# A change to a kernel

A Trainium2 kernel in raw Bass. Each change is traced through the code before it is run; then its result is given, and at the end why.

## The inputs

From the reference program:

~~~python
D_MODEL = 2048
BATCH = 1
SEQ = 256
DEPTH = 1
DEC_BATCH = 8
DEC_SEQ = 8
PAST_LEN = 2048
PAGE_SIZE = 128
SSM_WIDTH = 1024
SSM_GROUP_SIZE = 16
SSM_GROUPS = SSM_WIDTH // SSM_GROUP_SIZE
SSM_STATE = 64
DT_MIN = 0.001
DT_MAX = 0.1
HEAD_DIM = 128
HEADS_PER_GROUP = 4
WINDOWS = (128, 512, 2048)
DILATIONS = (1, 4, 16)
N_DIL_GROUPS = len(WINDOWS)
N_ATTN_HEADS = N_DIL_GROUPS * HEADS_PER_GROUP
QKV_WIDTH = N_ATTN_HEADS * HEAD_DIM
ATTN_OUT_WIDTH = HEADS_PER_GROUP * HEAD_DIM
ATTN_Q_BLOCK = 128
IN_SPLITS = (SSM_WIDTH, SSM_WIDTH + QKV_WIDTH, SSM_WIDTH + 2 * QKV_WIDTH,
             SSM_WIDTH + 3 * QKV_WIDTH, SSM_WIDTH + 3 * QKV_WIDTH + D_MODEL)
IN_WIDTH = SSM_WIDTH + 3 * QKV_WIDTH + 2 * D_MODEL
PEER_HEADS = 8
PEER_N_KEYS = 128
PEER_EXPERTS = PEER_N_KEYS ** 2
PEER_TOPK = 16
PEER_HALF_DIM = 128
PEER_QUERY_DIM = 2 * PEER_HALF_DIM
PEER_TOKEN_BLOCK = 128
DEEPNORM_ALPHA = (2.0 * DEPTH) ** 0.25
DEEPNORM_BETA = (8.0 * DEPTH) ** -0.25
LN_EPS = 1e-5
~~~

The reference program's inputs, by name, type and shape:

~~~text
x_prompt: float32 [1, 256, 2048]
x_sample: float32 [8, 8, 2048]
cache_kv_w128: float32 [8, 128, 2, 4, 128]
cache_kv_w512: float32 [8, 512, 2, 4, 128]
cache_kv_w2048: float32 [8, 2048, 2, 4, 128]
state_ssm: float32 [8, 64, 64, 2]
w_in: float32 [2048, 9728]
ssm_log_dt: float32 [64]
ssm_a_re: float32 [64, 64]
ssm_a_im: float32 [64, 64]
ssm_b_re: float32 [64, 64, 16]
ssm_b_im: float32 [64, 64, 16]
ssm_c_re: float32 [64, 16, 64]
ssm_c_im: float32 [64, 16, 64]
ssm_d: float32 [1024]
ssm_w_glu: float32 [1024, 1024]
w_branch_ssm: float32 [1024, 2048]
w_branch_attn: float32 [512, 2048]
w_out: float32 [2048, 2048]
ln1_g: float32 [2048]
ln1_b: float32 [2048]
peer_w_q: float32 [2048, 2048]
peer_sub_keys_1: float32 [128, 128]
peer_sub_keys_2: float32 [128, 128]
peer_u: float32 [16384, 2048]
peer_v: float32 [16384, 2048]
ln2_g: float32 [2048]
ln2_b: float32 [2048]
~~~

## The kernel

This version passes the check below. Parts that the changes do not touch are left out, as marked.

~~~python
from contextlib import ExitStack, contextmanager
import numpy as np
import concourse.bass as bass
from concourse import mybir
F32 = mybir.dt.float32
I32 = mybir.dt.int32
U32 = mybir.dt.uint32
ALU = mybir.AluOpType
ACT = mybir.ActivationFunctionType
AX = mybir.AxisListType
P = 128
D = 2048
KT = D // P
SEQ = 256
NB, NS = 8, 8
SAMPLE = NB * NS
T = SEQ + SAMPLE
PT = SEQ // P
TOK_TILES = [(0, P), (1, P), (2, SAMPLE)]
WS = 1024
QUADS = WS // P
STILES = 64 * 64 // P
PER_QUAD = STILES // QUADS
NFIN = 1 + NB
HD = 128
NG, NJ = 3, 4
WINDOWS, DILS = (128, 512, 2048), (1, 4, 16)
NHEAD = NG * NJ
QKV_TILES = 3 * NHEAD
CLASSES = (1, 4, NS)
CBLK = sum(CLASSES)
CSLOTS = 2
FAR = 1.0e30
PH, PK, PTOP = 8, 128, 16
EXPERTS = PH * PTOP
TILE_HEADS = (PH, PH, PH // 2)
CHUNK = 4
URING, VRING = 4, 8
ALPHA = 2.0 ** 0.25
EPS = 1e-5
NEG = -3.0e38
ROUND = 1.5 * 2.0 ** 23
TWO_PI_HI = 6.28125
TWO_PI_LO = 2.0 * float(np.pi) - TWO_PI_HI
PI_SAFE = 3.1415925
RING = 4
WSLOT = KT * P
PER_HEAD = 3 * NG
N_PRE = 4
N_SSM = N_PRE + 2 * QUADS
FILL = 8
O_FILL = N_PRE + QUADS
N_X = QUADS + QKV_TILES
N_GLU = N_X + QUADS // 2
N_MERGE = N_GLU + 3 * KT
N_OUT = N_MERGE + KT
N_ALL = N_OUT + KT
assert N_SSM + (NJ - 1) * FILL == N_X
class Chain:
    def __init__(self, eng, sem):
        self.eng, self.sem, self.done, self.base, self.i, self.per = eng, sem, 0, 0, None, 0
    def link(self, ins):
        self.done += 1
        ins.then_inc(self.sem, 1)
        if self.i is None:
            self.eng.wait_ge(self.sem, self.done)
        else:
            self.eng.wait_ge(self.sem, self.i * self.per + self.done)
    @contextmanager
    def loop(self, steps, per):
        base = self.done
        with self.eng.Fori(0, steps) as i:
            self.i, self.per = i, per
            yield i
        assert self.done - base == per, (self.done - base, per)
        self.i, self.done = None, base + steps * per
class Region:
    def __init__(self, arena, lo, hi):
        self.arena, self.at, self.hi = arena, lo, hi
    def take(self, *shape):
        n = int(np.prod(shape))
        lo = self.at
        self.at += n + n % 2
        assert self.at <= self.hi, (self.at, self.hi, shape)
        v = self.arena[:, lo:lo + n]
        if len(shape) > 1:
            c = "abcd"[:len(shape)]
            v = v.rearrange(f"p ({' '.join(c)}) -> p {' '.join(c)}", **dict(zip(c[1:], shape[1:])))
        return v
def spread(ap, dim, n):
    shape = list(ap.shape)
    return ap.unsqueeze(dim).to_broadcast(shape[:dim] + [n] + shape[dim:])
def layer_kernel(nc, A, O):
    with ExitStack() as ctx:
        COLS = 53200
        arena = ctx.enter_context(nc.sbuf_tensor("arena", [P, COLS], F32))
        ps = ctx.enter_context(nc.psum_tensor("ps", [P, 8, 512], F32))
        def sem(name):
            return ctx.enter_context(nc.semaphore(name))
        r = Region(arena, 0, COLS)
        xT = r.take(KT, T)
        ring = r.take(RING, WSLOT)
        ident = r.take(P)
        lo_qkv = r.at
        qkv = r.take(QKV_TILES, T)
        lo_g = r.at
        gT = r.take(QUADS, T)
        lo_a = r.at
        r = Region(arena, lo_a, COLS)
        rot = r.take(2, STILES, SEQ)
        hi_rot = r.at
        mag = r.take(STILES)
        fre = r.take(STILES)
        fim = r.take(STILES)
        h0m = r.take(STILES, 2, NB)
        rotx = r.take(2, 2, T)
        magx = r.take(2, T)
# ... lines 118 to 121 left out
        gw = r.take(2, T)
        hs = r.take(2, 2, T)
        hi_m = r.at
        uq = r.take(T)
        ypre = r.take(T)
        braw = r.take(2, P)
        craw = r.take(2, P)
        bbq = r.take(2, P)
        btq = r.take(2, P)
        ccq = r.take(2, P)
        dskip = r.take(QUADS)
# ... lines 133 to 219 left out
        wsem = [sem(f"weights_{k}") for k in range(RING)]
        used = sem("tile_multiplied")
        evac = sem("tile_evacuated")
# ... lines 223 to 230 left out
        bb_ready, bt_done, bt_ready = sem("b_scaled"), sem("b_transposed"), sem("b_staged")
        cc_ready = sem("c_staged")
        bu_ready, bu_free = sem("bu_ready"), sem("bu_free")
        rotx_ready, magx_ready = sem("rotx_ready"), sem("magx_ready")
        h_ready, y_done, fin_done = sem("h_ready"), sem("y_done"), sem("final_copied")
        ypre_ready, g_ready = sem("ypre_ready"), sem("gelu_ready")
# ... lines 237 to 267 left out
        def hold(eng):
            eng.sem_inc(passed, 1)
        def slot(k):
            return ring[:, k, :].rearrange("p (k m) -> p k m", m=P)
        block = ctx.enter_context(nc.Block())
        @block.sync
        def _(sp):
            def load(k, src, cols=WSLOT):
                sp.dma_start(ring[:, k, 0:cols], src).then_inc(wsem[k], 16)
            def w(n, k=None):
                load(n % RING, A["w"][n])
            for c in range(4):
                sp.dma_start(xT[:, 4 * c:4 * c + 4, :], A["xT"][:, 4 * c:4 * c + 4, :]).then_inc(x_in[c], 16)
                if c == 0:
                    w(0)
# ... lines 283 to 286 left out
                w(n)
            sp.dma_start(braw, A["ssm_b"][0]).then_inc(b_in, 16)
            sp.dma_start(craw, A["ssm_c"][0]).then_inc(c_in, 16)
            with sp.Fori(0, QUADS // 2) as i:
                for k in range(RING):
                    sp.wait_ge(used, i * RING + (k + 1))
                    load(k, A["w"][i * RING + (N_PRE + k)])
                    if k % 2 == 1:
                        q = i * 2 + k // 2
                        sp.wait_ge(bb_ready, q + 1)
                        sp.dma_start(braw, A["ssm_b"][q + 1]).then_inc(b_in, 16)
                        sp.wait_ge(cc_ready, q + 1)
                        sp.dma_start(craw, A["ssm_c"][q + 1]).then_inc(c_in, 16)
            for n in range(N_SSM, N_SSM + RING - 1):
                sp.wait_ge(used, n - RING + 1)
                w(n)
            sp.wait_ge(fin_done, STILES + 2)
            sp.dma_start(O["ssm"], fin).then_inc(stored, 16)
            sp.wait_ge(g_ready, QUADS + 1)
            for dst, name in ((dist, "dist"), (slopes, "slopes")):
                sp.dma_start(dst, A[name]).then_inc(att_in, 16)
            sp.dma_start(dist_c[0:SAMPLE], A["dist_c"]).then_inc(att_in, 16)
            sp.dma_start(dist_n[0:SAMPLE], A["dist_n"]).then_inc(att_in, 16)
            def caches(j, bs, name, buf, sems, used_):
                for b in bs:
                    sp.wait_ge(used_, j * NB + (b + 1))
                    sp.dma_start(buf[:, b % CSLOTS], A[name][j * NB + b]).then_inc(sems[b % CSLOTS], 16)
            def keys(j, *bs):
                caches(j, bs, "k_cache", kc, kcs, k_used)
            def values(j, *bs):
                caches(j, bs, "v_cache", vc, vcs, v_used)
            def fill(j, x):
                sp.wait_ge(used, j * FILL + (N_SSM + x - RING + 1))
                load(x % RING, A["w"][j * FILL + (N_SSM + x)])
            with sp.Fori(0, NJ - 1) as j:
                keys(j, 0, 1)
                values(j, 0, 1)
                fill(j, 3)
                keys(j, 2, 3)
                fill(j, 4)
                keys(j, 4, 5)
                fill(j, 5)
                keys(j, 6, 7)
                fill(j, 6)
                values(j, 2, 3)
                fill(j, 7)
                values(j, 4, 5)
                fill(j, 8)
                values(j, 6, 7)
                fill(j, 9)
                fill(j, 10)
            j = NJ - 1
            keys(j, 0, 1)
            values(j, 0, 1)
            fill(j, 3)
            keys(j, 2, 3, 4, 5)
            fill(j, 4)
            keys(j, 6, 7)
            values(j, 2, 3)
            fill(j, 5)
            values(j, 4, 5)
            fill(j, 6)
            values(j, 6, 7)
            fill(j, 7)
            sp.wait_ge(evac, N_X)
            for j in range(NJ):
                sp.dma_start(O["kv"][:, 2 * NG * j:2 * NG * (j + 1), :],
                             qkv[:, PER_HEAD * j + NG:PER_HEAD * (j + 1), :]).then_inc(stored, 16)
            assert (N_MERGE - N_GLU - RING) % (2 * RING) == RING and 3 * KT % RING == 0
            with sp.Fori(0, (N_MERGE - N_GLU - RING) // RING) as i:
                for k in range(RING):
                    sp.wait_ge(used, i * RING + (N_GLU + k + 1))
                    load(k, A["w"][i * RING + (N_GLU + RING + k)])
            sp.wait_ge(o_ready, NJ + 1)
# ... lines 361 to 386 left out
        def _(pe):
# ... lines 388 to 390 left out
            def matmuls(out, lhs, rhs, n, skip=False):
                for k in range(n):
                    ins = pe.matmul(out, lhs(k), rhs(k), start=(k == 0), stop=(k == n - 1))
                return ins
            def project(k, bank):
                return matmuls(ps[:, bank, 0:T], lambda t: slot(k)[:, t, :], lambda t: xT[:, t, :], KT)
            for n in range(N_PRE):
                pe.wait_ge(wsem[n], 16)
                if n >= 2:
                    pe.wait_ge(evac, n - 1)
                for t in range(KT):
                    if n == 0 and t % 4 == 0:
                        pe.wait_ge(x_in[t // 4], 16)
                    ins = pe.matmul(ps[:, n % 2, 0:T], slot(n)[:, t, :], xT[:, t, :], start=(t == 0), stop=(t == KT - 1))
                ins.then_inc(used, 1)
            def tile(i, k):
                pe.wait_ge(wsem[k], i * 16 + 32)
                pe.wait_ge(evac, i * RING + (N_PRE + k - 1))
                project(k, k % 2).then_inc(used, 1)
            def b_u(i, j):
                pe.wait_ge(bu_free, i * PER_QUAD + (j + 1))
                lo = 32 * j
                for part in range(2):
                    ins = pe.matmul(ps[:, 2 + 2 * (j % 2) + part, 0:T], btq[lo:lo + 32, part, :],
                                    uq[lo:lo + 32, :], start=True, stop=True)
                ins.then_inc(bu_ready, 1)
            def c_h(i, j):
                lo = 32 * j
                pe.wait_ge(h_ready, i * PER_QUAD + (j + 3))
                for part in range(2):
                    ins = pe.matmul(ps[lo:lo + 32, 6, 0:T], ccq[:, part, lo:lo + 32], hs[:, j % 2, part, :],
                                    start=(part == 0), stop=(part == 1))
                ins.then_inc(y_done, 1)
            with pe.Fori(0, QUADS // 2) as i:
                for k in (0, 2):
                    q = i * 2 + k // 2
                    tile(i, k)
                    pe.wait_ge(bb_ready, q + 1)
                    pe.wait_ge(bt_ready, q + 1)
                    for part in range(2):
                        ins = pe.transpose(ps[:, 7, part * P:part * P + P], bbq[:, part, :], ident)
                    ins.then_inc(bt_done, 1)
                    pe.wait_ge(bt_ready, q + 2)
                    pe.wait_ge(evac, q * 2 + (N_PRE + 1))
                    b_u(q, 0)
                    b_u(q, 1)
                    tile(i, k + 1)
                    pe.wait_ge(cc_ready, q + 1)
                    pe.wait_ge(ypre_ready, q + 1)
                    c_h(q, 0)
                    b_u(q, 2)
                    c_h(q, 1)
                    b_u(q, 3)
                    c_h(q, 2)
                    c_h(q, 3)
            def heads_tile(j, f):
                pe.wait_ge(wsem[f % RING], j * (16 * FILL // RING) + 16 * ((N_SSM + f) // RING + 1))
                pe.wait_ge(evac, j * FILL + (N_SSM + f))
                project(f % RING, 7).then_inc(used, 1)
            def gate_tile(j, m):
                k = (N_X + m // 2) % RING
                if m % 2 == 0:
                    pe.wait_ge(wsem[k], 16 * ((N_X + m // 2) // RING + 1))
                if m == 0:
                    pe.wait_ge(g_ready, QUADS + 1)
                    pe.wait_ge(evac, N_X)
                else:
                    pe.wait_ge(sig_ready, m)
                s = slot(k)[:, (m % 2) * QUADS:(m % 2 + 1) * QUADS, :]
                matmuls(ps[:, 7, 0:T], lambda t: s[:, t, :], lambda t: gT[:, t, :],
                        QUADS).then_inc(used if m % 2 else glu_done, 1)
# ... lines 462 to 545 left out
                    if b % 2 == 1:
                        between(j, NB // 2 + b // 2)
            with pe.Fori(0, NJ - 1) as j:
                attention(j, heads_tile)
            attention(NJ - 1, gate_tile)
            def merge_tile(i, k):
                p = 4 * (k % 2)
                def at(t):
                    n = 3 * k + t
                    pe.wait_ge(wsem[n % RING], i * (3 * 16) + 16 * (N_GLU // RING + n // RING + 1))
                    return slot(n % RING)
                s = at(0)
                pe.wait_ge(merged, i * 4 + (k + 1))
                matmuls(ps[:, p, 0:T], lambda t: s[:, t, :], lambda t: xT[:, t, :], KT).then_inc(used, 1)
                s = at(1)
                matmuls(ps[:, p + 1, 0:T], lambda t: s[:, t, :], lambda t: xT[:, t, :], KT).then_inc(used, 1)
                s = at(2)
                matmuls(ps[:, p + 2, 0:T], lambda t: s[:, t, :], lambda t: so[:, t, :], QUADS)
                matmuls(ps[:, p + 3, 0:T], lambda t: s[:, QUADS + t, :], lambda t: qkv[:, PER_HEAD * t, :],
                        NJ).then_inc(used, 1)
# ... lines 566 to 599 left out
            def subkey_scores(i, k):
                p = k % 2
                pe.wait_ge(qh_ready, i * RING + (k + 3))
                pe.wait_ge(sx_ready, i * RING + (k + 1))
                for a, rows in TOK_TILES:
                    ins = pe.matmul(ps[0:rows, 2 + p, a * PK:(a + 1) * PK], qh[:, p, a * P:a * P + rows],
                                    k12[:, p, :], start=(a == 0), stop=(a == 2), skip_group_check=True)
                ins.then_inc(psc_done, 1)
# ... lines 608 to 641 left out
        def _(act):
# ... lines 643 to 651 left out
            def evacuate(dst, bank):
                act.activation(dst, ps[:, bank, 0:T], ACT.Copy).then_inc(evac, 1)
            for n in range(N_PRE):
                act.wait_ge(used, n + 1)
                evacuate(qkv[:, n, :], n % 2)
            def mag_row(i, j):
                act.wait_ge(h_ready, i * PER_QUAD + (j + 1))
                hold(act)
                act.activation(magx[:, j % 2, :], mask, ACT.Copy,
                               scale=mag[:, bass.ds(i * PER_QUAD + j, 1)]).then_inc(magx_ready, 1)
            act.wait_ge(su_act, 1)
            with act.Fori(0, QUADS // 2) as i:
                for k in (0, 2):
                    q = i * 2 + k // 2
                    act.wait_ge(used, q * 2 + (N_PRE + 1))
                    act.wait_ge(bu_ready, q * PER_QUAD + 1)
                    act.wait_ge(ypre_ready, q + 1)
                    evacuate(uq, 0)
                    mag_row(q, 0)
                    mag_row(q, 1)
                    act.wait_ge(bt_done, q + 2)
                    act.activation(btq, ps[:, 7, 0:2 * P].rearrange("p (a b) -> p a b", a=2),
                                   ACT.Copy).then_inc(bt_ready, 1)
                    act.wait_ge(c_in, q * 16 + 16)
                    act.wait_ge(y_done, q * PER_QUAD + 2)
                    act.activation(ccq[:, 0, :], craw[:, 0, :], ACT.Copy)
                    act.activation(ccq[:, 1, :], craw[:, 1, :], ACT.Copy, scale=-1.0).then_inc(cc_ready, 1)
                    act.wait_ge(used, q * 2 + (N_PRE + 2))
                    hold(act)
                    evacuate(qkv[:, i * 2 + (N_PRE + k // 2), :], 1)
                    mag_row(q, 2)
                    mag_row(q, 3)
                    act.wait_ge(ypre_ready, q + 2)
                    hold(act)
                    act.activation(gT[:, i * 2 + k // 2, :], ypre, ACT.Gelu_apprx_tanh).then_inc(g_ready, 1)
            def heads_tile(j, f):
                act.wait_ge(used, j * FILL + (N_SSM + f + 1))
                hold(act)
                evacuate(qkv[:, j * FILL + (O_FILL + f), :], 7)
            def gate_tile(j, m):
                if m % 2 == 0:
                    act.wait_ge(glu_done, m // 2 + 1)
                else:
                    act.wait_ge(used, N_X + m // 2 + 1)
                if m >= 2:
                    act.wait_ge(so_ready, m - 1)
                act.activation(sig[:, m % 2, :], ps[:, 7, 0:T], ACT.Sigmoid).then_inc(sig_ready, 1)
            def attention(j, between):
                act.wait_ge(evac, j * PER_HEAD + (2 * PER_HEAD - 1))
                act.wait_ge(k_used, j * NB + 2)
                hold(act)
                act.activation(qs, qkv[:, bass.ds(j * PER_HEAD, NG), :], ACT.Copy, scale=HD ** -0.5).then_inc(qs_ready, 1)
                act.wait_ge(vt_done, j + 2)
                act.activation(vtok.rearrange("p a g d -> p a (g d)"), ps[:, 0:PT, 0:NG * P], ACT.Copy)
                act.activation(vnew[0:SAMPLE], ps[0:SAMPLE, 2, 0:NG * P].rearrange("p (g d) -> p g d", g=NG),
                               ACT.Copy).then_inc(vt_ready, 1)
                def exp(w, s, rows):
                    act.wait_ge(mx, j * 3 + (w + 1))
                    act.activation(s, s, ACT.Exp, bias=st[0:rows, w, 0:1], accum_out=st[0:rows, w, 1:2]).then_inc(ex, 1)
                exp(0, s0, P)
                exp(1, s1, P)
                for f in range(3):
                    between(j, f)
                exp(2, scn[0:SAMPLE], SAMPLE)
                between(j, 3)
                act.wait_ge(pt_done, j * 3 + 2)
                act.activation(pt0, ps[:, 3, 0:NG * P].rearrange("p (g d) -> p g d", g=NG), ACT.Copy).then_inc(pt_ready, 1)
                act.wait_ge(pt_done, j * 3 + 3)
                act.activation(pt1[:, 0:4, :], ps[:, 4, :].rearrange("p (g d) -> p g d", g=4), ACT.Copy)
                act.activation(pt1[:, 4:6, :], ps[:, 2, 0:2 * P].rearrange("p (g d) -> p g d", g=2),
                               ACT.Copy).then_inc(pt_ready, 1)
                act.wait_ge(pt_done, j * 3 + 4)
                blocks_ = ps[:, 1, 0:2 * NG * SAMPLE].rearrange("p (g d) -> p g d", g=2 * NG)
                act.activation(ptc, blocks_[:, 0:NG, :], ACT.Copy)
                act.activation(ptn[0:SAMPLE], blocks_[0:SAMPLE, NG:2 * NG, :], ACT.Copy).then_inc(pt_ready, 1)
                for f in range(4, FILL):
                    between(j, f)
                act.wait_ge(v_used, j * NB + (NB + 2))
                hold(act)
                act.activation(qkv[:, bass.ds(j * PER_HEAD, 1), :], ps[:, 0:1, 0:T], ACT.Copy).then_inc(o_ready, 1)
            with act.Fori(0, NJ - 1) as j:
                attention(j, heads_tile)
            attention(NJ - 1, gate_tile)
            with act.Fori(0, KT // 4) as i:
                for k in range(4):
                    act.wait_ge(used, i * 12 + (N_GLU + 3 * k + 2))
                    act.wait_ge(merged, i * 4 + (k + 1))
                    b0 = 4 * (k % 2)
# ... lines 740 to 767 left out
            def gate_exp(a):
                act.wait_ge(gd_ready, a + 1)
                g = gate[:, a, 0:TILE_HEADS[a] * PTOP]
                act.activation(g, g, ACT.Exp).then_inc(ge_ready, 1)
            def chunk_gelu(a, h, c):
                act.wait_ge(u_used, h * PTOP + (a * EXPERTS + CHUNK * (c + 1) + URING))
                act.activation(gel[:, c % 2, :], act_[:, c % 2, :],
                               ACT.Gelu_apprx_tanh).then_inc(gelu_ready, 1)
            def norm_sqrt(a, rows):
                act.wait_ge(l2_sq, a + 1)
                act.activation(lnr[0:rows, 1:2], lnr[0:rows, 0:1], ACT.Sqrt).then_inc(rs_ready, 1)
# ... lines 779 to 791 left out
        def _(pool):
# ... lines 793 to 795 left out
            def rotation(i, j):
                pool.wait_ge(h_ready, i * PER_QUAD + (j + 1))
                hold(pool)
                s = i * PER_QUAD + j
                dst = rotx[:, j % 2]
                pool.tensor_copy(dst[:, :, 0:SEQ], rot[:, :, s, :])
                pool.tensor_copy(dst[:, :, SEQ:T].rearrange("p c (b l) -> p c b l", b=NB),
                                 spread(rot[:, :, s, 0:NS], 2, NB)).then_inc(rotx_ready, 1)
            def keep_final(i, j):
                pool.wait_ge(h_ready, i * PER_QUAD + (j + 3))
                hold(pool)
                pool.tensor_copy(fin[:, i * PER_QUAD + j], hs[:, j % 2, :, SEQ - 1:T:NS]).then_inc(fin_done, 1)
            with pool.Fori(0, QUADS) as i:
# ... lines 809 to 815 left out
                keep_final(i, 3)
            pool.wait_ge(fin_done, STILES + 2)
            chain.link(pool.memset(arena[:, lo_qz:hi_qz], 0.0))
            with pool.Fori(0, NJ) as j:
                pool.wait_ge(evac, j * PER_HEAD + (2 * PER_HEAD - 1))
                pool.wait_ge(vt_done, j + 1)
                hold(pool)
                pool.tensor_copy(vs, qkv[:, bass.ds(j * PER_HEAD + 2 * NG, NG), :]).then_inc(vs_ready, 1)
                pool.wait_ge(qs_ready, j + 1)
                pool.wait_ge(k_used, j * NB + 2)
# ... lines 826 to 834 left out
            def gather(table, half, s, buf, used_, sems, h, n):
                pool.wait_ge(used_, h * PTOP + (n + 1))
                hold(pool)
                off = bass.IndirectOffsetOnAxis(half[:, n % 8:n % 8 + 1], 0)
                pool.indirect_dma_start(buf[s], None, A[table], off).then_inc(sems[s], 16)
# ... lines 840 to 851 left out
        def _(dve):
# ... lines 853 to 857 left out
            TT, TS, STT = dve.tensor_tensor, dve.tensor_scalar, dve.scalar_tensor_tensor
# ... lines 859 to 865 left out
            link(TS(s_r, s_r, PI_SAFE, -PI_SAFE, ALU.min, ALU.max))
            link(STT(s_p, s_r, -1.0, s_r, ALU.mult, ALU.max))
            TS(s_p, s_p, -1.0, float(np.pi) / 2, ALU.mult, ALU.add).then_inc(su_arg, 1)
            link(TT(s_den, s_are, s_are, ALU.mult))
            link(TT(s_q, s_aim, s_aim, ALU.mult))
            link(TT(s_den, s_den, s_q, ALU.add))
            link(dve.reciprocal(s_den, s_den))
# ... lines 873 to 903 left out
            def states(i, j):
                p = j % 2
                s = i * PER_QUAD + j
                bu = ps[:, 2 + 2 * p:4 + 2 * p, 0:T]
                cos, sin = spread(rotx[:, p, 0, :], 1, 2), spread(rotx[:, p, 1, :], 1, 2)
                dve.wait_ge(bu_ready, i * PER_QUAD + (j + 2))
                dve.wait_ge(rotx_ready, i * PER_QUAD + (j + 1))
                dve.wait_ge(h_ready, i * PER_QUAD + (j + 2))
                TT(m1, bu, cos, ALU.mult)
                TT(m2, bu, sin, ALU.mult).then_inc(bu_free, 1)
                dve.wait_ge(bu_free, i * PER_QUAD + (j + 3))
                TT(gw[:, 0, :], m1[:, 0, :], m2[:, 1, :], ALU.add)
                link(TT(gw[:, 1, :], m1[:, 1, :], m2[:, 0, :], ALU.subtract))
                starts = gw[:, :, SEQ:T:NS]
                link(TT(starts, starts, h0m[:, s], ALU.add))
                dve.wait_ge(magx_ready, i * PER_QUAD + (j + 1))
                for c in range(2):
                    ins = dve.tensor_tensor_scan(m1[:, c, :], magx[:, p, :], gw[:, c, :], 0.0, ALU.mult, ALU.add)
                link(ins)
                TT(m2, m1, cos, ALU.mult)
                link(TT(gw, m1, sin, ALU.mult))
                dve.wait_ge(y_done, i * PER_QUAD + (j + 1))
                dve.wait_ge(fin_done, i * PER_QUAD + (j + 1))
                TT(hs[:, p, 0, :], m2[:, 0, :], gw[:, 1, :], ALU.subtract)
                TT(hs[:, p, 1, :], m2[:, 1, :], gw[:, 0, :], ALU.add).then_inc(h_ready, 1)
            def quad_states(i, q):
                quad = bass.ds(q * PER_QUAD, PER_QUAD)
                br = braw.rearrange("p c (j k) -> p c j k", j=PER_QUAD)
                t1 = m1[:, :, 0:P].rearrange("p c (j k) -> p c j k", j=PER_QUAD)
                t2 = m2[:, :, 0:P].rearrange("p c (j k) -> p c j k", j=PER_QUAD)
                dve.wait_ge(b_in, q * 16 + 16)
                dve.wait_ge(h_ready, q * PER_QUAD + 2)
                TT(t1, br, spread(spread(fre[:, quad], 2, 32), 1, 2), ALU.mult)
                link(TT(t2, br, spread(spread(fim[:, quad], 2, 32), 1, 2), ALU.mult))
                dve.wait_ge(bt_done, q + 1)
                TT(bbq[:, 0, :], m1[:, 0, 0:P], m2[:, 1, 0:P], ALU.subtract)
                TT(bbq[:, 1, :], m1[:, 1, 0:P], m2[:, 0, 0:P], ALU.add).then_inc(bb_ready, 1)
                dve.wait_ge(bb_ready, q + 1)
                for j in range(PER_QUAD):
                    states(q, j)
                dve.wait_ge(y_done, q * PER_QUAD + (PER_QUAD + 2))
                dve.wait_ge(g_ready, q + 1)
                STT(ypre, uq, dskip[:, bass.ds(q, 1)], ps[:, 6, 0:T], ALU.mult, ALU.add).then_inc(ypre_ready, 1)
            with chain.loop(QUADS // 2, 2 * (1 + 4 * PER_QUAD)) as i:
                quad_states(i, i * 2)
                quad_states(i, i * 2 + 1)
            dve.wait_ge(att_in, 4 * 16)
            def gate_product(m):
                dve.wait_ge(sig_ready, m + 1)
                TT(so[:, m, :], gT[:, m, :], sig[:, m % 2, :], ALU.mult).then_inc(so_ready, 1)
            def attention(j, products):
                link(dve.tensor_copy(nsl, slopes[:, j, :]))
                def negative_max(w, s, rows):
                    dve.tensor_reduce(st[0:rows, w, 0:1], s, AX.XY if len(s.shape) == 3 else AX.X, ALU.max,
                                      negate=True).then_inc(mx, 1)
                def normalise(w, s, rows):
                    dve.wait_ge(ex, j * 3 + (w + 1))
                    link(dve.reciprocal(st[0:rows, w, 2:3], st[0:rows, w, 1:2]))
                    TS(s, s, st[0:rows, w, 2:3], None, ALU.mult).then_inc(p_ready, 1)
                dve.wait_ge(sc0_done, j + 1)
                dve.wait_ge(pt_done, j * 3 + 1)
                for g in range(NG):
                    ins = STT(s0[:, g, :], dist[:, g, P:SEQ], nsl[:, g:g + 1], ps[:, 3, g * P:(g + 1) * P],
                              ALU.mult, ALU.add)
                link(ins)
                negative_max(0, s0, P)
                dve.wait_ge(sc1_done, j + 1)
                for g in range(NG):
                    ins = STT(s1[:, g, :], dist[:, g, :], nsl[:, g:g + 1],
                              ps[:, 4 + g // 2, (g % 2) * SEQ:(g % 2 + 1) * SEQ], ALU.mult, ALU.add)
                link(ins)
                negative_max(1, s1, P)
                normalise(0, s0, P)
                normalise(1, s1, P)
                for m in products[:3]:
                    gate_product(m)
                dve.wait_ge(k_used, j * NB + (NB + 2))
                R = SAMPLE
                for g in range(NG):
                    STT(sc[0:R, g, :], dist_c[0:R, g, :], nsl[0:R, g:g + 1], ps[0:R, 6, g * P:(g + 1) * P],
                        ALU.mult, ALU.add)
                    ins = STT(sn[0:R, g, :], dist_n[0:R, g, :], nsl[0:R, g:g + 1], ps[0:R, 5, SEQ + g * R:SEQ + (g + 1) * R],
                              ALU.mult, ALU.add)
                link(ins)
                negative_max(2, scn[0:R], R)
                for m in products[3:4]:
                    gate_product(m)
                normalise(2, scn[0:R], R)
                for m in products[4:]:
                    gate_product(m)
# ... lines 994 to 1062 left out
            TOPK_LINKS = 14
            def gates(a):
                dve.sem_inc(gd_ready, 1)
                dve.wait_ge(ge_ready, a + 1)
                heads = TILE_HEADS[a]
                gv = gate[:, a, 0:heads * PTOP].rearrange("p (h k) -> p h k", h=heads)
                gs = gsum[:, 0:heads]
                link(dve.tensor_reduce(gs, gv, AX.X, ALU.add))
                link(dve.reciprocal(gs, gs))
                link(TT(gv, gv, spread(gs, 2, PTOP), ALU.mult))
# ... lines 1073 to 1076 left out
            CHUNKS = PTOP // CHUNK
            def dot(a, h, c, k):
                dve.wait_ge(usem[k], h * (16 * CHUNKS) + 16 * (a * (EXPERTS // URING) + c + 1))
                dve.tensor_tensor_reduce(ub[k], ub[k], htok[:, a, :], 1.0, 0.0, ALU.mult,
                                         ALU.add, act_[:, c % 2, k:k + 1]).then_inc(u_used, 1)
            def weights(a, h, c):
                dve.wait_ge(gelu_ready, h * CHUNKS + (a * (EXPERTS // CHUNK) + c + 1))
                link(TT(wgt[:, c % 2, :], gel[:, c % 2, :], gate[:, a, bass.ds(h * PTOP + c * CHUNK, CHUNK)],
                        ALU.mult))
            def diagonal(a, h, c, k):
                dve.wait_ge(v_used2, h * PTOP + (a * EXPERTS + c * CHUNK + k + 1 + VRING - CHUNK))
                n = P if a < PT else SAMPLE
                TS(diag[:, k, 0:n], (ident if a < PT else pairs)[:, 0:n], wgt[:, c % 2, k:k + 1], None,
                   ALU.mult).then_inc(dg_ready, 1)
# ... lines 1091 to 1103 left out
            def second_norm(a, rows):
                R = slice(0, rows)
# ... lines 1106 to 1145 left out
def tiles_of(w, k, n):
    K, N = w.shape
    assert K == k * P
    return np.ascontiguousarray(w.reshape(k, P, N // n, n).transpose(2, 1, 0, 3))
def constants():
# ... lines 1151 to 1170 left out
    return {
        "ident": np.eye(P, dtype=f), "ones": np.full((P, P), 1.0 / D, f), "mask": mask.astype(f),
        "iota": np.tile(np.arange(PTOP, dtype=f), (P, 1)),
        "slopes": np.tile(slopes.reshape(NG, NJ).T.astype(f)[None], (P, 1, 1)),
        "dist": dist.astype(f), "dist_c": dist_c.astype(f), "dist_n": dist_n.astype(f),
    }
def lay_out(x):
# ... lines 1178 to 1181 left out
    u, heads, gs, ga = w[:QUADS], w[QUADS:QUADS + QKV_TILES], w[N_X:N_X + KT], w[N_X + KT:]
    heads = heads.reshape(3, NG, NJ, *heads.shape[1:]).swapaxes(1, 2).swapaxes(0, 1)
    heads = heads.reshape(QKV_TILES, *heads.shape[3:])
    order = list(heads[:N_PRE])
    for q in range(QUADS):
        order += [u[q], heads[N_PRE + q]]
    order += list(heads[O_FILL:])
    glu = tiles_of(x["ssm_w_glu"], QUADS, P).reshape(QUADS // 2, 2, P, QUADS * P).swapaxes(1, 2)
    bs, ba = tiles_of(x["w_branch_ssm"], QUADS, P), tiles_of(x["w_branch_attn"], NJ, P)
# ... lines 1191 to 1196 left out
    def states(a):
        return np.moveaxis(a.reshape(STILES, P, *a.shape[2:]), 1, 0)
# ... lines 1199 to 1202 left out
    def blocks(re, im):
        both = np.stack([re, im], axis=2).reshape(QUADS, PER_QUAD, 2, 64, 2, 16)
        o = np.zeros((QUADS + 1, 2, 64, 2, PER_QUAD, 2, 16), np.float32)
        for half in range(2):
            o[:QUADS, half, :, :, :, half] = both[:, :, half].transpose(0, 2, 3, 1, 4)
        return o.reshape(QUADS + 1, P, 2, P)
# ... lines 1209 to 1218 left out
    out["ln2"] = np.stack([np.tile(x["ln2_g"], (P, 1)), np.tile(x["ln2_b"], (P, 1))])
# ... lines 1220 to 1222 left out
OUTS = {"y": (T, D), "kv": (P, 2 * NHEAD, T), "ssm": (P, STILES, 2, NFIN)}
def kernel(**inputs):
# ... lines 1225 to 1228 left out
    A = {k: nc.dram_tensor(f"in_{k}", v.shape, F32, kind="ExternalInput").ap() for k, v in arrays.items()}
    O = {k: nc.dram_tensor(f"out_{k}", s, F32, kind="ExternalOutput").ap() for k, s in OUTS.items()}
# ... lines 1231 to 1239 left out
~~~

## The check

Each version is built for the chip and then run in the instruction-level simulator with its race detector on. The run must end, and the outputs must be finite and agree with the reference within bounds. A version can fail by a data race, a semaphore race, a deadlock, NaN or inf, wrong values, a read of memory that it has not written, or a refusal by the build. The simulator fills memory that was never written with NaN and refuses most reads of bytes that still belong to an earlier tile. The race detector takes semaphore waits and drains, with what follows from them, as order. Queue order serves between TensorE's matmuls and transposes, except in the row-tile case below; on another engine it does not order a compute instruction's write after an earlier compute instruction's read, whatever the distance. It also counts as data races, when nothing orders them, two engines on one PSUM bank and 32-partition quadrant, reads included; two matmuls from different row tiles of one tiling mode into one bank and quadrant; and two Pool instructions in which different Q7 cores both read or both write the same 16 partitions, the cores being counted from each operand's start partition. A wait on an engine's compute instruction covers its earlier compute instructions. Most reads of SBUF or PSUM bytes last written under another tensor's name are refused, padding included.

## Change 1, to the kernel above

~~~diff
--- before.py
+++ after.py
@@ -46,10 +46,11 @@
 RING = 4
 WSLOT = KT * P
 PER_HEAD = 3 * NG
-N_PRE = 4
-N_SSM = N_PRE + 2 * QUADS
-FILL = 8
-O_FILL = N_PRE + QUADS
+N_PRE = 8
+N_SSM = N_PRE + 3 * QUADS
+BODY = 4
+FILL = 4
+O_FILL = N_PRE + 2 * QUADS
 N_X = QUADS + QKV_TILES
 N_GLU = N_X + QUADS // 2
 N_MERGE = N_GLU + 3 * KT
@@ -110,8 +111,8 @@
         rot = r.take(2, STILES, SEQ)
         hi_rot = r.at
         mag = r.take(STILES)
-        fre = r.take(STILES)
-        fim = r.take(STILES)
+        fre_z, fim_z = (r.take(STILES + PER_QUAD) for _ in range(2))
+        fre, fim = fre_z[:, 0:STILES], fim_z[:, 0:STILES]
         h0m = r.take(STILES, 2, NB)
         rotx = r.take(2, 2, T)
         magx = r.take(2, T)
@@ -122,7 +123,7 @@
         gw = r.take(2, T)
         hs = r.take(2, 2, T)
         hi_m = r.at
-        uq = r.take(T)
+        uq = r.take(2, T)
         ypre = r.take(T)
         braw = r.take(2, P)
         craw = r.take(2, P)
@@ -287,12 +288,15 @@
                 w(n)
             sp.dma_start(braw, A["ssm_b"][0]).then_inc(b_in, 16)
             sp.dma_start(craw, A["ssm_c"][0]).then_inc(c_in, 16)
-            with sp.Fori(0, QUADS // 2) as i:
-                for k in range(RING):
-                    sp.wait_ge(used, i * RING + (k + 1))
-                    load(k, A["w"][i * RING + (N_PRE + k)])
-                    if k % 2 == 1:
-                        q = i * 2 + k // 2
+            for n in range(RING, N_PRE):
+                sp.wait_ge(used, n - RING + 1)
+                w(n)
+            with sp.Fori(0, QUADS // BODY) as i:
+                for k in range(3 * BODY):
+                    q = i * BODY + k // 3
+                    sp.wait_ge(used, i * (3 * BODY) + (N_PRE - RING + k + 1))
+                    load(k % RING, A["w"][i * (3 * BODY) + (N_PRE + k)])
+                    if k % 3 == 2:
                         sp.wait_ge(bb_ready, q + 1)
                         sp.dma_start(braw, A["ssm_b"][q + 1]).then_inc(b_in, 16)
                         sp.wait_ge(cc_ready, q + 1)
@@ -318,36 +322,19 @@
             def fill(j, x):
                 sp.wait_ge(used, j * FILL + (N_SSM + x - RING + 1))
                 load(x % RING, A["w"][j * FILL + (N_SSM + x)])
-            with sp.Fori(0, NJ - 1) as j:
+            with sp.Fori(0, NJ) as j:
                 keys(j, 0, 1)
                 values(j, 0, 1)
                 fill(j, 3)
-                keys(j, 2, 3)
+                keys(j, 2, 3, 4, 5)
                 fill(j, 4)
-                keys(j, 4, 5)
+                keys(j, 6, 7)
+                values(j, 2, 3)
                 fill(j, 5)
-                keys(j, 6, 7)
+                values(j, 4, 5)
                 fill(j, 6)
-                values(j, 2, 3)
-                fill(j, 7)
-                values(j, 4, 5)
-                fill(j, 8)
                 values(j, 6, 7)
-                fill(j, 9)
-                fill(j, 10)
-            j = NJ - 1
-            keys(j, 0, 1)
-            values(j, 0, 1)
-            fill(j, 3)
-            keys(j, 2, 3, 4, 5)
-            fill(j, 4)
-            keys(j, 6, 7)
-            values(j, 2, 3)
-            fill(j, 5)
-            values(j, 4, 5)
-            fill(j, 6)
-            values(j, 6, 7)
-            fill(j, 7)
+            fill(NJ - 1, 7)
             sp.wait_ge(evac, N_X)
             for j in range(NJ):
                 sp.dma_start(O["kv"][:, 2 * NG * j:2 * NG * (j + 1), :],
@@ -395,58 +382,69 @@
             def project(k, bank):
                 return matmuls(ps[:, bank, 0:T], lambda t: slot(k)[:, t, :], lambda t: xT[:, t, :], KT)
             for n in range(N_PRE):
-                pe.wait_ge(wsem[n], 16)
+                pe.wait_ge(wsem[n % RING], 16 * (n // RING + 1))
                 if n >= 2:
                     pe.wait_ge(evac, n - 1)
                 for t in range(KT):
                     if n == 0 and t % 4 == 0:
                         pe.wait_ge(x_in[t // 4], 16)
-                    ins = pe.matmul(ps[:, n % 2, 0:T], slot(n)[:, t, :], xT[:, t, :], start=(t == 0), stop=(t == KT - 1))
+                    ins = pe.matmul(ps[:, n % 2, 0:T], slot(n % RING)[:, t, :], xT[:, t, :], start=(t == 0),
+                                    stop=(t == KT - 1))
                 ins.then_inc(used, 1)
             def tile(i, k):
-                pe.wait_ge(wsem[k], i * 16 + 32)
-                pe.wait_ge(evac, i * RING + (N_PRE + k - 1))
-                project(k, k % 2).then_inc(used, 1)
-            def b_u(i, j):
-                pe.wait_ge(bu_free, i * PER_QUAD + (j + 1))
+                pe.wait_ge(wsem[k % RING], i * (3 * BODY // RING * 16) + 16 * ((N_PRE + k) // RING + 1))
+                pe.wait_ge(evac, i * (3 * BODY) + (N_PRE + k - 1))
+                project(k % RING, k % 2).then_inc(used, 1)
+            def b_transposed(q):
+                pe.wait_ge(bb_ready, q + 1)
+                pe.wait_ge(bt_ready, q + 1)
+                for part in range(2):
+                    ins = pe.transpose(ps[:, 7, part * P:part * P + P], bbq[:, part, :], ident)
+                ins.then_inc(bt_done, 1)
+            def b_u(q, j, u):
+                pe.wait_ge(bu_free, q * PER_QUAD + (j + 1))
                 lo = 32 * j
                 for part in range(2):
                     ins = pe.matmul(ps[:, 2 + 2 * (j % 2) + part, 0:T], btq[lo:lo + 32, part, :],
-                                    uq[lo:lo + 32, :], start=True, stop=True)
+                                    u[lo:lo + 32, :], start=True, stop=True)
                 ins.then_inc(bu_ready, 1)
-            def c_h(i, j):
+            def c_h(q, j):
                 lo = 32 * j
-                pe.wait_ge(h_ready, i * PER_QUAD + (j + 3))
+                pe.wait_ge(h_ready, q * PER_QUAD + (j + 3))
                 for part in range(2):
                     ins = pe.matmul(ps[lo:lo + 32, 6, 0:T], ccq[:, part, lo:lo + 32], hs[:, j % 2, part, :],
                                     start=(part == 0), stop=(part == 1))
                 ins.then_inc(y_done, 1)
-            with pe.Fori(0, QUADS // 2) as i:
-                for k in (0, 2):
-                    q = i * 2 + k // 2
-                    tile(i, k)
-                    pe.wait_ge(bb_ready, q + 1)
-                    pe.wait_ge(bt_ready, q + 1)
-                    for part in range(2):
-                        ins = pe.transpose(ps[:, 7, part * P:part * P + P], bbq[:, part, :], ident)
-                    ins.then_inc(bt_done, 1)
+            b_transposed(0)
+            with pe.Fori(0, QUADS // BODY) as i:
+                tile(i, 0)
+                for k in range(BODY):
+                    q = i * BODY + k
+                    u = uq[:, k % 2]
                     pe.wait_ge(bt_ready, q + 2)
-                    pe.wait_ge(evac, q * 2 + (N_PRE + 1))
-                    b_u(q, 0)
-                    b_u(q, 1)
-                    tile(i, k + 1)
+                    pe.wait_ge(evac, q * 3 + (N_PRE + 1))
+                    b_u(q, 0, u)
+                    b_u(q, 1, u)
+                    tile(i, 3 * k + 1)
                     pe.wait_ge(cc_ready, q + 1)
                     pe.wait_ge(ypre_ready, q + 1)
                     c_h(q, 0)
-                    b_u(q, 2)
+                    b_u(q, 2, u)
                     c_h(q, 1)
-                    b_u(q, 3)
+                    b_u(q, 3, u)
+                    tile(i, 3 * k + 2)
                     c_h(q, 2)
+                    b_transposed(q + 1)
+                    if k < BODY - 1:
+                        tile(i, 3 * k + 3)
                     c_h(q, 3)
             def heads_tile(j, f):
                 pe.wait_ge(wsem[f % RING], j * (16 * FILL // RING) + 16 * ((N_SSM + f) // RING + 1))
                 pe.wait_ge(evac, j * FILL + (N_SSM + f))
                 project(f % RING, 7).then_inc(used, 1)
+            def fill_tile(j, x):
+                if x % 2 == 1:
+                    heads_tile(j, x // 2)
             def gate_tile(j, m):
                 k = (N_X + m // 2) % RING
                 if m % 2 == 0:
@@ -546,7 +544,7 @@
                     if b % 2 == 1:
                         between(j, NB // 2 + b // 2)
             with pe.Fori(0, NJ - 1) as j:
-                attention(j, heads_tile)
+                attention(j, fill_tile)
             attention(NJ - 1, gate_tile)
             def merge_tile(i, k):
                 p = 4 * (k % 2)
@@ -659,35 +657,49 @@
                 hold(act)
                 act.activation(magx[:, j % 2, :], mask, ACT.Copy,
                                scale=mag[:, bass.ds(i * PER_QUAD + j, 1)]).then_inc(magx_ready, 1)
+            def stage_b(q):
+                act.wait_ge(bt_done, q + 2)
+                act.wait_ge(bu_ready, q * PER_QUAD + 1)
+                act.activation(btq, ps[:, 7, 0:2 * P].rearrange("p (a b) -> p a b", a=2),
+                               ACT.Copy).then_inc(bt_ready, 1)
+            def stage_u(q, k):
+                act.wait_ge(used, q * 3 + (N_PRE + 1))
+                act.wait_ge(ypre_ready, q + (0 if k else 1))
+                hold(act)
+                evacuate(uq[:, k % 2], 3 * k % 2)
+            def stage_head(i, q, k, x):
+                act.wait_ge(used, q * 3 + (N_PRE + x + 2))
+                hold(act)
+                evacuate(qkv[:, i * (2 * BODY) + (N_PRE + 2 * k + x), :], (3 * k + 1 + x) % 2)
             act.wait_ge(su_act, 1)
-            with act.Fori(0, QUADS // 2) as i:
-                for k in (0, 2):
-                    q = i * 2 + k // 2
-                    act.wait_ge(used, q * 2 + (N_PRE + 1))
-                    act.wait_ge(bu_ready, q * PER_QUAD + 1)
-                    act.wait_ge(ypre_ready, q + 1)
-                    evacuate(uq, 0)
+            stage_b(0)
+            with act.Fori(0, QUADS // BODY) as i:
+                stage_u(i * BODY, 0)
+                for k in range(BODY):
+                    q = i * BODY + k
                     mag_row(q, 0)
                     mag_row(q, 1)
-                    act.wait_ge(bt_done, q + 2)
-                    act.activation(btq, ps[:, 7, 0:2 * P].rearrange("p (a b) -> p a b", a=2),
-                                   ACT.Copy).then_inc(bt_ready, 1)
                     act.wait_ge(c_in, q * 16 + 16)
                     act.wait_ge(y_done, q * PER_QUAD + 2)
                     act.activation(ccq[:, 0, :], craw[:, 0, :], ACT.Copy)
                     act.activation(ccq[:, 1, :], craw[:, 1, :], ACT.Copy, scale=-1.0).then_inc(cc_ready, 1)
-                    act.wait_ge(used, q * 2 + (N_PRE + 2))
-                    hold(act)
-                    evacuate(qkv[:, i * 2 + (N_PRE + k // 2), :], 1)
+                    stage_head(i, q, k, 0)
                     mag_row(q, 2)
                     mag_row(q, 3)
+                    stage_head(i, q, k, 1)
+                    stage_b(q + 1)
+                    if k < BODY - 1:
+                        stage_u(q + 1, k + 1)
                     act.wait_ge(ypre_ready, q + 2)
                     hold(act)
-                    act.activation(gT[:, i * 2 + k // 2, :], ypre, ACT.Gelu_apprx_tanh).then_inc(g_ready, 1)
+                    act.activation(gT[:, i * BODY + k, :], ypre, ACT.Gelu_apprx_tanh).then_inc(g_ready, 1)
             def heads_tile(j, f):
                 act.wait_ge(used, j * FILL + (N_SSM + f + 1))
                 hold(act)
                 evacuate(qkv[:, j * FILL + (O_FILL + f), :], 7)
+            def fill_tile(j, x):
+                if x % 2 == 1:
+                    heads_tile(j, x // 2)
             def gate_tile(j, m):
                 if m % 2 == 0:
                     act.wait_ge(glu_done, m // 2 + 1)
@@ -697,7 +709,7 @@
                     act.wait_ge(so_ready, m - 1)
                 act.activation(sig[:, m % 2, :], ps[:, 7, 0:T], ACT.Sigmoid).then_inc(sig_ready, 1)
             def attention(j, between):
-                act.wait_ge(evac, j * PER_HEAD + (2 * PER_HEAD - 1))
+                act.wait_ge(evac, j * FILL + N_SSM)
                 act.wait_ge(k_used, j * NB + 2)
                 hold(act)
                 act.activation(qs, qkv[:, bass.ds(j * PER_HEAD, NG), :], ACT.Copy, scale=HD ** -0.5).then_inc(qs_ready, 1)
@@ -710,8 +722,8 @@
                     act.activation(s, s, ACT.Exp, bias=st[0:rows, w, 0:1], accum_out=st[0:rows, w, 1:2]).then_inc(ex, 1)
                 exp(0, s0, P)
                 exp(1, s1, P)
-                for f in range(3):
-                    between(j, f)
+                for x in range(3):
+                    between(j, x)
                 exp(2, scn[0:SAMPLE], SAMPLE)
                 between(j, 3)
                 act.wait_ge(pt_done, j * 3 + 2)
@@ -724,13 +736,13 @@
                 blocks_ = ps[:, 1, 0:2 * NG * SAMPLE].rearrange("p (g d) -> p g d", g=2 * NG)
                 act.activation(ptc, blocks_[:, 0:NG, :], ACT.Copy)
                 act.activation(ptn[0:SAMPLE], blocks_[0:SAMPLE, NG:2 * NG, :], ACT.Copy).then_inc(pt_ready, 1)
-                for f in range(4, FILL):
-                    between(j, f)
+                for x in range(4, NB):
+                    between(j, x)
                 act.wait_ge(v_used, j * NB + (NB + 2))
                 hold(act)
                 act.activation(qkv[:, bass.ds(j * PER_HEAD, 1), :], ps[:, 0:1, 0:T], ACT.Copy).then_inc(o_ready, 1)
             with act.Fori(0, NJ - 1) as j:
-                attention(j, heads_tile)
+                attention(j, fill_tile)
             attention(NJ - 1, gate_tile)
             with act.Fori(0, KT // 4) as i:
                 for k in range(4):
@@ -817,7 +829,7 @@
             pool.wait_ge(fin_done, STILES + 2)
             chain.link(pool.memset(arena[:, lo_qz:hi_qz], 0.0))
             with pool.Fori(0, NJ) as j:
-                pool.wait_ge(evac, j * PER_HEAD + (2 * PER_HEAD - 1))
+                pool.wait_ge(evac, j * FILL + N_SSM)
                 pool.wait_ge(vt_done, j + 1)
                 hold(pool)
                 pool.tensor_copy(vs, qkv[:, bass.ds(j * PER_HEAD + 2 * NG, NG), :]).then_inc(vs_ready, 1)
@@ -866,6 +878,8 @@
             link(TS(s_r, s_r, PI_SAFE, -PI_SAFE, ALU.min, ALU.max))
             link(STT(s_p, s_r, -1.0, s_r, ALU.mult, ALU.max))
             TS(s_p, s_p, -1.0, float(np.pi) / 2, ALU.mult, ALU.add).then_inc(su_arg, 1)
+            dve.memset(fre_z[:, STILES:], 0.0)
+            dve.memset(fim_z[:, STILES:], 0.0)
             link(TT(s_den, s_are, s_are, ALU.mult))
             link(TT(s_q, s_aim, s_aim, ALU.mult))
             link(TT(s_den, s_den, s_q, ALU.add))
@@ -926,27 +940,31 @@
                 dve.wait_ge(fin_done, i * PER_QUAD + (j + 1))
                 TT(hs[:, p, 0, :], m2[:, 0, :], gw[:, 1, :], ALU.subtract)
                 TT(hs[:, p, 1, :], m2[:, 1, :], gw[:, 0, :], ALU.add).then_inc(h_ready, 1)
-            def quad_states(i, q):
+            def scale_b(q):
                 quad = bass.ds(q * PER_QUAD, PER_QUAD)
                 br = braw.rearrange("p c (j k) -> p c j k", j=PER_QUAD)
                 t1 = m1[:, :, 0:P].rearrange("p c (j k) -> p c j k", j=PER_QUAD)
                 t2 = m2[:, :, 0:P].rearrange("p c (j k) -> p c j k", j=PER_QUAD)
                 dve.wait_ge(b_in, q * 16 + 16)
-                dve.wait_ge(h_ready, q * PER_QUAD + 2)
-                TT(t1, br, spread(spread(fre[:, quad], 2, 32), 1, 2), ALU.mult)
-                link(TT(t2, br, spread(spread(fim[:, quad], 2, 32), 1, 2), ALU.mult))
+                TT(t1, br, spread(spread(fre_z[:, quad], 2, 32), 1, 2), ALU.mult)
+                link(TT(t2, br, spread(spread(fim_z[:, quad], 2, 32), 1, 2), ALU.mult))
                 dve.wait_ge(bt_done, q + 1)
                 TT(bbq[:, 0, :], m1[:, 0, 0:P], m2[:, 1, 0:P], ALU.subtract)
                 TT(bbq[:, 1, :], m1[:, 1, 0:P], m2[:, 0, 0:P], ALU.add).then_inc(bb_ready, 1)
                 dve.wait_ge(bb_ready, q + 1)
-                for j in range(PER_QUAD):
-                    states(q, j)
-                dve.wait_ge(y_done, q * PER_QUAD + (PER_QUAD + 2))
-                dve.wait_ge(g_ready, q + 1)
-                STT(ypre, uq, dskip[:, bass.ds(q, 1)], ps[:, 6, 0:T], ALU.mult, ALU.add).then_inc(ypre_ready, 1)
-            with chain.loop(QUADS // 2, 2 * (1 + 4 * PER_QUAD)) as i:
-                quad_states(i, i * 2)
-                quad_states(i, i * 2 + 1)
+            scale_b(0)
+            with chain.loop(QUADS // BODY, BODY * (1 + 4 * PER_QUAD)) as i:
+                for k in range(BODY):
+                    q = i * BODY + k
+                    for j in range(PER_QUAD - 1):
+                        states(q, j)
+                    dve.wait_ge(h_ready, q * PER_QUAD + (PER_QUAD + 1))
+                    scale_b(q + 1)
+                    states(q, PER_QUAD - 1)
+                    dve.wait_ge(y_done, q * PER_QUAD + (PER_QUAD + 2))
+                    dve.wait_ge(g_ready, q + 1)
+                    STT(ypre, uq[:, k % 2], dskip[:, bass.ds(q, 1)], ps[:, 6, 0:T], ALU.mult,
+                        ALU.add).then_inc(ypre_ready, 1)
             dve.wait_ge(att_in, 4 * 16)
             def gate_product(m):
                 dve.wait_ge(sig_ready, m + 1)
@@ -1184,7 +1202,7 @@
     heads = heads.reshape(QKV_TILES, *heads.shape[3:])
     order = list(heads[:N_PRE])
     for q in range(QUADS):
-        order += [u[q], heads[N_PRE + q]]
+        order += [u[q], heads[N_PRE + 2 * q], heads[N_PRE + 2 * q + 1]]
     order += list(heads[O_FILL:])
     glu = tiles_of(x["ssm_w_glu"], QUADS, P).reshape(QUADS // 2, 2, P, QUADS * P).swapaxes(1, 2)
     bs, ba = tiles_of(x["w_branch_ssm"], QUADS, P), tiles_of(x["w_branch_attn"], NJ, P)
~~~

### Trace

1. Hunks in order.
- Constants: N_PRE 8, N_SSM 32, BODY 4, FILL 4, O_FILL 24.
- `fre_z`, `fim_z`: 36 columns, with `fre`, `fim` as views of the first 32.
- `uq` doubled.
- SP: preload of tiles 4 to 7, a 2-trip loop of 12 loads, one attention loop for all four j, then `fill(NJ - 1, 7)`.
- PE: modulo slots, three tiles per quad on banks 0/1, `b_transposed(q+1)` on bank 7 moved before `c_h(q,3)`, `fill_tile` on odd x.
- ACT: `stage_b`, `stage_u`, `stage_head`, with new evac waits in attention.
- Pool: new evac wait.
- DVE: two memsets, `scale_b` split out and moved ahead of `states(q,3)`.
- Host: weight order.

2. Totals. The assert gives 32 + 3*4 = 44 = N_X. Per quad the host order is u, head 8+2q, head 9+2q, then heads[24:]. ACT writes `qkv[i*8 + 8 + 2k + x]`, ending at 23 for i=1, k=3, x=1; the fills write `j*4 + 24 + f`, ending at 35. Tile order and destination agree.

3. Ring slots. Preloads 4..7 wait used 1..4. PE wants `16 * (n // RING + 1)`, so 32 for n=4. In the loop, tile 8+k+12i waits used 5+k+12i, which counts its slot's previous tile. PE's `tile(0,0)` wants 48, `tile(0,4)` 64, `tile(1,0)` 96: third, fourth and sixth loads of slot 0. The header of the loop over `w(n)` before these preloads is left out; the added `range(RING, N_PRE)` fits only if that loop stops at RING, which the printed lines do not show.

4. Could SP's in-order waits starve PE? At k=2 SP has loaded tiles 8, 9, 10 and waits bb_ready 1 and cc_ready 1. ACT's cc_ready 1 follows stage_b(0) and stage_u(0), needing only tile 8. At k=5 it has loaded through 13 and waits cc_ready 2; ACT reaches it after tiles 9, 10 and 11. bb_ready 2 comes from scale_b(1), whose b_in 32 was issued at k=2. At q=7, SP issues `ssm_b[8]` after cc_ready 8, supplying b_in 144 for scale_b(8). The host array has QUADS + 1 blocks. No cycle appears.

5. Initial semaphore values are set in left-out lines; the old waits imply h_ready 2, y_done 2, bu_free 2, and bu_ready, bt_done, bt_ready, ypre_ready, g_ready 1. With them, the quad cycle for q=0 runs:
- PE: tile 8, b_u 0 and 1, tile 9, c_h 0, b_u 2, c_h 1, b_u 3, tile 10, c_h 2, transposes for q=1, tile 11, c_h 3.
- DVE: states 0, 1, 2, then h_ready 5, scale_b(1), states 3, ypre.
- ACT: mag 0 and 1, ccq, head, mag 2 and 3, head, stage_b(1), stage_u(1), gelu.

The transposes need bb_ready 2, which needs states 2, which needs b_u 2 and mag 2; all come earlier. c_h 3 needs states 3, which needs b_u 3 and mag 3, also earlier. stage_u(1) needs tile 11, issued before c_h 3. Tile 11 waits evac 10, the first head. At q=3 no extra tile is issued and the next trip starts with `tile(1,0)`, wanting evac 19; ACT has made 20 by its second head. Progress holds.

6. Projection banks. Tile n waits evac n-1, covering tile n-2 on the same bank. ACT evacuates u, head, head in tile order, with banks `3 * k % 2` and `(3 * k + 1 + x) % 2`; for k=1 that is 1, 0, 1 against PE tiles 3, 4, 5 on 1, 0, 1. BODY*3 = 12 is even, so parity survives the trip.

7. Is `uq` overwritten while read? stage_u(2) rewrites half 0, read by ypre(0) and b_u(0,*). It waits ypre_ready 2, which is ypre(0) done, and stage_b(2) before it waited bu_ready 9, all b_u through quad 1. At k=0 the wait is q+1, stricter. PE's evac wait `q * 3 + (N_PRE + 1)` counts exactly u(q); DVE's read follows through y_done, after PE passed that wait.

8. Does scale_b(q+1) trample m1/m2, given the removed wait? The replacement `dve.wait_ge(h_ready, q * PER_QUAD + (PER_QUAD + 1))` is 2 + 4q + 3, i.e. states(q,2) finished with its reads. Inside, the link covers t1 and t2, bt_done q+2 covers the earlier transposes of bbq, and bb_ready precedes states(q,3). The check's rule that a wait on an engine's compute instruction covers its earlier compute instructions serves the first TT of each pair. For scale_b(0) the dropped wait was for h_ready 2, the implied starting value; setup that might share m1 is left out.

9. `btq` and bank 7. stage_b(q+1) waits all four b_u of q via bu_ready 4q+5, and bt_done q+3. The transposes of q+1 wait bt_ready q+2, so ACT has read bank 7. That satisfies the Trainium skill's PSUM page, which asks for semaphore guarding by bank and quadrant.

10. Quad 8 reads `fre_z[:, 32:36]`. Those columns are memset, and the following linked TT waits over the memsets. The loop's link count is 4*(1 + 16) = 68 as declared; scale_b(0)'s single link sits before the base.

11. Is bank 7 safe after the loop? The 32nd evac is head 1 of quad 7, before stage_b(8) in ACT order, so `evac 32` in heads_tile(0,0) does not itself cover that read. However, the first filled tile is x=1, between key blocks; qs is made by ACT after stage_b(8), and qs_ready's completion covers it. PE's waits inside attention are left out; score work before x=1 needs qs. The arena reuse by SP waits g_ready 9, behind stage_b(8) and PE's last transpose.

12. Are banks 0/1 free at attention's start? Tile 31's evacuation now follows mag_row(7,3), so fin_done no longer implies it. Pool's new `evac, j * FILL + N_SSM` restores it before vs_ready. PE's use of vs is unseen, but vs exists for its transposes. Heads available at j are 24+4j against the 9(j+1) needed: 36 against 36 at j=3.

13. Fill loop. SP fill(j,3) waits used 32+4j; fill(j,6) waits 35+4j, satisfied at x=5. Loads run 35..38, 39..42, 43..46, 47..50, then 51, ending at N_GLU+3. For f=0 PE wants wsem 16*9 + 16j, the matching load. ACT's odd x order matches, giving evac 44.

14. Space grows by 8 + 320 columns (1312 bytes). The full total rests on left-out takes, so it cannot be formed.

15. Forecast: no printed line yields a failure. The riskiest new access is scale_b(q+1) writing m1/m2 ahead of states(q,3), closed by the h_ready wait at q*4+5. Residual risk lies in the unseen preload header, arena fit and PE attention waits. A pass is expected.

Verdict before the run: it passes the check (chance of passing: 80 in 100).

### Result

The version passed the check.

## Why change 1 passed

A near version deadlocked:

~~~text
DeadlockException: Deadlock detected!
simulate(): machine quiescent with 40 timeline(s) still parked — deadlock:
  Core 0: ACT waits for an instruction of its own.
  The program has branches, so an instruction said to be still to come may never run.
  Core 0: ACT is stuck at I-7622 (FusedRegOps, just before kernel.py:716): tile_evacuated (S
~~~

From that version to this one:

~~~diff
--- before.py
+++ after.py
@@ -295,10 +295,9 @@
                 for k in range(3 * BODY):
                     q = i * BODY + k // 3
-                    if k % 3 == 0:
-                        sp.wait_ge(bb_ready, q + 1)
-                        sp.dma_start(braw, A["ssm_b"][q + 1]).then_inc(b_in, 16)
                     sp.wait_ge(used, i * (3 * BODY) + (N_PRE - RING + k + 1))
                     load(k % RING, A["w"][i * (3 * BODY) + (N_PRE + k)])
                     if k % 3 == 2:
+                        sp.wait_ge(bb_ready, q + 1)
+                        sp.dma_start(braw, A["ssm_b"][q + 1]).then_inc(b_in, 16)
                         sp.wait_ge(cc_ready, q + 1)
                         sp.dma_start(craw, A["ssm_c"][q + 1]).then_inc(c_in, 16)
@@ -724,6 +723,6 @@
                 exp(0, s0, P)
                 exp(1, s1, P)
-                for f in range(3):
-                    between(j, f)
+                for x in range(3):
+                    between(j, x)
                 exp(2, scn[0:SAMPLE], SAMPLE)
                 between(j, 3)
@@ -738,6 +737,6 @@
                 act.activation(ptc, blocks_[:, 0:NG, :], ACT.Copy)
                 act.activation(ptn[0:SAMPLE], blocks_[0:SAMPLE, NG:2 * NG, :], ACT.Copy).then_inc(pt_ready, 1)
-                for f in range(4, FILL):
-                    between(j, f)
+                for x in range(4, NB):
+                    between(j, x)
                 act.wait_ge(v_used, j * NB + (NB + 2))
                 hold(act)
~~~

The easiest place to break was ACT's side of the fill, where FILL changed meaning. Before the change it was both heads per trip and the bound of ACT's `between` loop. Now FILL is 4, while `fill_tile` acts only on odd x out of eight positions. ACT keeps all four heads through `for x in range(3)`, `between(j, 3)` and `for x in range(4, NB)`: x = 1, 3, 5, 7. Evac therefore rises from 32 to 36, 40 and 44 over the three trips, meeting `act.wait_ge(evac, j * FILL + N_SSM)` each time.

The near version kept `for f in range(4, FILL)`, which is empty at FILL 4. Only x = 1 and x = 3 ran, so evac ended trip 0 at 34. At j = 1 ACT asks for 36, and only ACT raises evac: "ACT waits for an instruction of its own", on `tile_evacuated`. The message names engine and semaphore; the trip is likely, by this count. PE's f = 3 tile would also want 35.

The deciding rule comes from the code: evac counts evacuations, so each wait's count must be issued earlier in ACT's stream. The shared-bank and buffer moves hold by their own waits, such as `dve.wait_ge(h_ready, q * PER_QUAD + (PER_QUAD + 1))`.

On a chip. No chip run of this version is shown, and a pass in the simulator leaves that open.

The trace in hindsight. The forecast was right. Step 13 decided it: evac 44 and the wsem counts recount correctly. It is thin, though: "ACT's odd x order matches" is stated without quoting `range(4, NB)`, the bound the near version lacked. Step 4 has one false detail: at q=7 SP issues `ssm_b[8]` after its wait for bb_ready 8 and before its wait for cc_ready 8, which gates `ssm_c[8]`; b_in 144 and the step's conclusion stand. Steps 3, 5, 8, 11, 12 and 14 lean on left-out lines: the preload header, starting semaphore values, setup's use of m1, PE's attention waits and the full arena total. The pass settles those doubts for the simulator's check only.

To carry over. When a constant that counts tiles per trip changes and the tiles move to a subset of loop positions, recheck every loop bounded by that constant, and count the increments per trip against the engine's own next wait.
